# Prefetch in the PLE projection stage and staging of the projected rows for the last gating stage of a conv/retention/FFN block

A Trainium2 kernel in Tile, reviewed for correctness before it was run.

## The reference

~~~python
import jax, jax.numpy as jnp
from jax import lax
import numpy as np
D_MODEL = 1024
BATCH = 1
SEQ = 1024
DEPTH = 1
D_MIX = D_MODEL
D_CONV = D_MIX // 2
D_RET = D_MIX - D_CONV
N_RET_HEADS = 4
RET_HEAD_DIM = D_RET // N_RET_HEADS
CONV_WIDTH = 31
CHUNK = 128
D_FF = ((8 * D_MODEL // 3 + 255) // 256) * 256
D_PLE = 256
ROPE_BASE = 10000.0
EPS = 1e-6
D_IN = 2 * D_CONV + 4 * D_RET
kernel_name = "hymba_conformer_retention_block"
def rmsnorm(x, w):
    xf = x.astype(jnp.float32)
    y = xf * lax.rsqrt(jnp.mean(xf * xf, axis=-1, keepdims=True) + EPS)
    return (y * w.astype(jnp.float32)).astype(x.dtype)
def layernorm(x, w, b):
    xf = x.astype(jnp.float32)
    mu = jnp.mean(xf, axis=-1, keepdims=True)
    var = jnp.mean(jnp.square(xf - mu), axis=-1, keepdims=True)
    y = (xf - mu) * lax.rsqrt(var + EPS)
    return (y * w.astype(jnp.float32) + b.astype(jnp.float32)).astype(x.dtype)
def rotary(t, pos):
    half = t.shape[-1] // 2
    freqs = ROPE_BASE ** (-jnp.arange(half, dtype=jnp.float32) / half)
    ang = pos[:, None] * freqs[None, :]
    cos = jnp.cos(ang)[None, :, None, :]
    sin = jnp.sin(ang)[None, :, None, :]
    t1, t2 = t[..., :half], t[..., half:]
    return jnp.concatenate([t1 * cos - t2 * sin, t1 * sin + t2 * cos], axis=-1)
def conformer_conv(u_a, u_b, dw_w, dw_b, ln_w, ln_b):
    u = u_a * jax.nn.sigmoid(u_b)
    y = lax.conv_general_dilated(
        u, dw_w[:, None, :].astype(u.dtype), window_strides=(1,),
        padding=[(CONV_WIDTH - 1, 0)],
        dimension_numbers=("NWC", "WIO", "NWC"),
        feature_group_count=D_CONV)
    y = y + dw_b
    y = layernorm(y, ln_w, ln_b)
    return jax.nn.silu(y)
def chunkwise_retention(q, k, v):
    b, s, h, dh = q.shape
    nc = s // CHUNK
    log_g = jnp.log(1.0 - 2.0 ** (-5.0 - jnp.arange(h, dtype=jnp.float32)))
    idx = jnp.arange(CHUNK, dtype=jnp.float32)
    rel = idx[:, None] - idx[None, :]
    decay_in = jnp.where(rel >= 0, jnp.exp(log_g[:, None, None] * jnp.maximum(rel, 0.0)), 0.0)
    q_decay = jnp.exp(log_g[:, None] * (idx + 1.0))[None, :, :, None]
    k_decay = jnp.exp(log_g[:, None] * (CHUNK - 1.0 - idx))[None, :, :, None]
    chunk_decay = jnp.exp(log_g * CHUNK)[None, :, None, None]
    def to_chunks(t):
        return t.reshape(b, nc, CHUNK, h, dh).transpose(1, 0, 3, 2, 4)
    def step(state, qkv):
        qc, kc, vc = qkv
        scores = jnp.einsum("bhid,bhjd->bhij", qc, kc) * decay_in[None]
        inner = jnp.einsum("bhij,bhjd->bhid", scores, vc)
        cross = jnp.einsum("bhid,bhde->bhie", qc, state) * q_decay
        new_state = state * chunk_decay + jnp.einsum("bhjd,bhje->bhde", kc * k_decay, vc)
        return new_state, inner + cross
    state0 = jnp.zeros((b, h, dh, dh), jnp.float32)
    _, out = lax.scan(step, state0, (to_chunks(q), to_chunks(k), to_chunks(v)))
    return out.transpose(1, 0, 3, 2, 4).reshape(b, s, h, dh)
def retention_group(hq, hk, hv, hg):
    b, s, _ = hq.shape
    shp = (b, s, N_RET_HEADS, RET_HEAD_DIM)
    pos = jnp.arange(s, dtype=jnp.float32)
    q = rotary(hq.reshape(shp).astype(jnp.float32), pos)
    k = rotary(hk.reshape(shp).astype(jnp.float32), pos) * (RET_HEAD_DIM ** -0.5)
    v = hv.reshape(shp).astype(jnp.float32)
    o = chunkwise_retention(q, k, v)
    o = o * lax.rsqrt(jnp.mean(o * o, axis=-1, keepdims=True) + EPS)
    o = o.reshape(b, s, D_RET).astype(hg.dtype)
    return jax.nn.silu(hg) * o
def setup_inputs(seed: int = 0) -> dict:
    key = jax.random.key(seed)
    ks = jax.random.split(key, 20)
    f32 = jnp.float32
    def nrm(k, shape, scale):
        return jax.random.normal(k, shape, f32) * scale
    def gain(k, shape):
        return 1.0 + 0.01 * jax.random.normal(k, shape, f32)
    L = DEPTH
    return {
        "x": nrm(ks[0], (BATCH, SEQ, D_MODEL), 1.0),
        "p": nrm(ks[1], (DEPTH, BATCH, SEQ, D_PLE), 1.0),
        "mix_pre_norm": gain(ks[2], (L, D_MODEL)),
        "w_in": nrm(ks[3], (L, D_MODEL, D_IN), D_MODEL ** -0.5),
        "conv_dw_w": nrm(ks[4], (L, CONV_WIDTH, D_CONV), CONV_WIDTH ** -0.5),
        "conv_dw_b": nrm(ks[5], (L, D_CONV), 0.01),
        "conv_ln_w": gain(ks[6], (L, D_CONV)),
        "conv_ln_b": nrm(ks[7], (L, D_CONV), 0.01),
        "w_out": nrm(ks[8], (L, D_MIX, D_MODEL), D_MIX ** -0.5),
        "mix_post_norm": gain(ks[9], (L, D_MODEL)),
        "ffn_pre_norm": gain(ks[10], (L, D_MODEL)),
        "w_ffn_gate": nrm(ks[11], (L, D_MODEL, D_FF), D_MODEL ** -0.5),
        "w_ffn_up": nrm(ks[12], (L, D_MODEL, D_FF), D_MODEL ** -0.5),
        "w_ffn_down": nrm(ks[13], (L, D_FF, D_MODEL), D_FF ** -0.5),
        "ffn_post_norm": gain(ks[14], (L, D_MODEL)),
        "w_ple_gate": nrm(ks[15], (L, D_MODEL, D_MODEL), D_MODEL ** -0.5),
        "w_ple_proj": nrm(ks[16], (L, D_PLE, D_MODEL), D_PLE ** -0.5),
        "ple_post_norm": gain(ks[17], (L, D_MODEL)),
    }
def reference(x, p, mix_pre_norm, w_in, conv_dw_w, conv_dw_b, conv_ln_w, conv_ln_b,
              w_out, mix_post_norm, ffn_pre_norm, w_ffn_gate, w_ffn_up, w_ffn_down,
              ffn_post_norm, w_ple_gate, w_ple_proj, ple_post_norm):
    for i in range(DEPTH):
        h = rmsnorm(x, mix_pre_norm[i])
        u = h @ w_in[i]
        c0, c1 = D_CONV, 2 * D_CONV
        u_a, u_b = u[..., :c0], u[..., c0:c1]
        hq = u[..., c1:c1 + D_RET]
        hk = u[..., c1 + D_RET:c1 + 2 * D_RET]
        hv = u[..., c1 + 2 * D_RET:c1 + 3 * D_RET]
        hg = u[..., c1 + 3 * D_RET:]
        y_conv = conformer_conv(u_a, u_b, conv_dw_w[i], conv_dw_b[i], conv_ln_w[i], conv_ln_b[i])
        y_ret = retention_group(hq, hk, hv, hg)
        y = jnp.concatenate([y_conv, y_ret], axis=-1) @ w_out[i]
        x = x + rmsnorm(y, mix_post_norm[i])
        h = rmsnorm(x, ffn_pre_norm[i])
        f = (jax.nn.silu(h @ w_ffn_gate[i]) * (h @ w_ffn_up[i])) @ w_ffn_down[i]
        x = x + rmsnorm(f, ffn_post_norm[i])
        e = jax.nn.sigmoid(x @ w_ple_gate[i]) * (p[i].astype(x.dtype) @ w_ple_proj[i])
        x = x + rmsnorm(e, ple_post_norm[i])
    return x
_drawn_inputs = setup_inputs
def setup_inputs(seed=0):
    import zlib
    import numpy as np
    out = dict(_drawn_inputs(seed))
    spreads = {}
    factors = {'mix_pre_norm': 12.188,
     'conv_dw_b': 15.701,
     'conv_ln_w': 36.962,
     'conv_ln_b': 38.432,
     'mix_post_norm': 32.619,
     'ffn_pre_norm': 39.768,
     'ffn_post_norm': 175.449,
     'ple_post_norm': 200.0}
    for name, (base, spread) in spreads.items():
        noise = np.random.default_rng([zlib.crc32(name.encode()), seed]).standard_normal(out[name].shape)
        drawn = base * np.exp(spread * noise) if base else spread * noise
        out[name] = __import__('jax').numpy.asarray(drawn.astype(out[name].dtype))
    for name, factor in factors.items():
        out[name] = (out[name] * factor).astype(out[name].dtype)
    return out
~~~

## The kernel before

This version deadlocked:

~~~text
DeadlockException: Deadlock detected!
Tile raw_7606 (needed by I-7607, InstDMACopy from kernel.py::86) is waiting for a slot of tag 'raw' (without tag= or offset=, a tile's tag is its name) of pool 'wp' (bufs=2); all of that tag's slots are held by raw_7594, raw_7600.
Tile wh_7592 (needed by I-7596, InstTensorCopy from kernel.py::77) is waiting for a slot of tag 'wh' (without tag= or offset=, a tile's tag is its name) of pool 'wp' (bufs=4); all of that tag's slots are held by wh_7256, wh_7314, wh_7324, wh_7586.
Tile wbh_7924 (needed by I-7925, InstDMACopy from kernel.py::183) is waiting for a slot of tag 'wbh' (without tag= or offset=, a tile's tag is its name) of pool 'io' (bufs=1); all of that tag's slots are held by wbh_7584.
Tile tmp_7781 (needed by I-7782, InstActivation from kernel.py::568) is waiting for a slot of tag 'tmp' (without tag= or offset=, a tile's tag is its name) of pool 'io' (bufs=3); all of that tag's slots are held by tmp_7651, tmp_7699, tmp_7747.
Tile bb_7890 (needed by I-7891, InstMatmult from kernel.py::81) is waiting for a slot of tag 'bb' (without tag= or offset=, a tile's tag is its name) of pool 'ps_b' (bufs=4); all of that tag's slots are held by bb_7754, bb_7788, bb_7822, bb_7856.
If the tiles on a line above must be live at the same time, raise bufs= for their tag or give some of them another tag.
  line 631, in kernel: with tile.TileContext(nc) as tc:
~~~

~~~python
import math
from contextlib import ExitStack
import concourse.bass as bass
import concourse.tile as tile
from concourse import mybir
from concourse._compat import with_exitstack
F32 = mybir.dt.float32
F32R = mybir.dt.float32r
AF = mybir.ActivationFunctionType
ALU = mybir.AluOpType
P = 128
S = 1024
D = 1024
NT = S // P
KC = D // P
HALF = 512
NC = 4
NH = 4
TAPS = 31
DFF = 2816
NM = DFF // P
EPS = 1e-6
WARM = 15
GAMMA = [1.0 - 2.0 ** (-5.0 - h) for h in range(NH)]
V_CW = 0
V_CB = NC * TAPS
V_LW = V_CB + NC
V_LB = V_LW + NC
V_MW = V_LB + NC
V_N = V_MW + KC
C_ID = 0
C_TRI = P
C_GP = 2 * P
C_GK = C_GP + NH
C_GQ = C_GK + NH
C_GQ2 = C_GQ + NH
C_MH = C_GQ2 + NH
C_N = C_MH + NT
@with_exitstack
def block_kernel(ctx: ExitStack, tc: tile.TileContext, a, out):
    nc = tc.nc
    const = ctx.enter_context(tc.tile_pool(name="const", bufs=1))
    wp = ctx.enter_context(tc.tile_pool(name="wp", bufs=4))
    io = ctx.enter_context(tc.tile_pool(name="io", bufs=3))
    act = ctx.enter_context(tc.tile_pool(name="act", bufs=9))
    sm = ctx.enter_context(tc.tile_pool(name="sm", bufs=4))
    ps_b = ctx.enter_context(tc.tile_pool(name="ps_b", bufs=4, space=bass.MemoryType.PSUM))
    ps_m = ctx.enter_context(tc.tile_pool(name="ps_m", bufs=4, space=bass.MemoryType.PSUM))
    dram = ctx.enter_context(tc.tile_pool(name="dram", bufs=1, space=bass.MemoryType.DRAM))
    def bank(pool=None):
        pool = pool or ps_m
        nm = "bb" if pool is ps_b else "mb"
        return pool.tile([P, HALF], F32, name=nm, tag=nm)
    def tmp():
        return io.tile([P, HALF], F32, name="tmp", tag="tmp", bufs=3)
    def wb_half(name, c):
        w = io.tile([P, HALF], F32, name="wbh", tag="wbh", bufs=1)
        bcast_row(w, a[name][c * HALF:(c + 1) * HALF])
        return w
    def small(n=1, name="st", bufs=6):
        return sm.tile([P, n], F32, name=name, tag=f"{name}{n}", bufs=bufs)
    def slot(dt, name):
        return act.tile([P, 4 * S], dt, name=name, tag="act")
    def rows(t):
        return [t[:, i * S:(i + 1) * S] for i in range(4)]
    def halves(t):
        return t.rearrange("p (k x) -> p k x", k=KC)
    def f32(t):
        return t.bitcast(F32)
    cst = const.tile([P, C_N], F32, name="cst")
    vec = const.tile([P, V_N], F32, name="vec")
    junk = const.tile([P, HALF], F32, name="junk")
    ssa = const.tile([P, NT], F32, name="ssa")
    ident = cst[:, C_ID:C_ID + P]
    tri = cst[:, C_TRI:C_TRI + P]
    def split(dst_hi, dst_lo, src, pool_lo=False):
        nc.scalar.copy(out=dst_hi, in_=src)
        eng = nc.gpsimd if pool_lo else nc.vector
        eng.tensor_tensor(out=dst_lo, in0=src, in1=f32(dst_hi), op=ALU.subtract)
    def mm3(ps, sh, sl, mh, ml, first, last):
        nc.tensor.matmul(ps, lhsT=sh, rhs=mh, start=first, stop=False)
        nc.tensor.matmul(ps, lhsT=sh, rhs=ml, start=False, stop=False)
        nc.tensor.matmul(ps, lhsT=sl, rhs=mh, start=False, stop=last)
    def load_split(src, dst_hi, dst_lo, pool_lo=False):
        raw = wp.tile(list(src.shape), F32, name="raw", tag="raw", bufs=2)
        nc.sync.dma_start(out=raw, in_=src)
        split(dst_hi, dst_lo, raw, pool_lo)
    order = []
    A_BLOCK = {}
    def add_block(b):
        A_BLOCK[b] = len(order)
        order.append(a["w_in"][b])
    PROJ = []
    B_, K_, Q_, G_ = 4, 12, 8, 20
    for c in range(2):
        add_block(B_ + c)
        add_block(c)
        if c == 0:
            first_v = len(order)
            order += [a["w_v"][j] for j in range(4)]
    for h in range(NH):
        add_block(K_ + h)
        add_block(Q_ + h)
        if h < 2:
            PROJ.append(len(order))
            order += [a["p"][:, :, h * HALF:(h + 1) * HALF].rearrange("k p x -> p k x")] + [a["w_ple_proj"][n] for n in range(2)]
            add_block(B_ + h + 2)
            add_block(h + 2)
        elif h == 2:
            add_block(G_)
    for h in range(1, NH):
        add_block(G_ + h)
    n_pool = len(order)
    first_out = len(order)
    order += [a["w_out"][c, j] for c in range(2) for j in range(4)]
    first_gate = len(order)
    for m in range(NM):
        order += [a["w_gate"][m], a["w_up"][m]]
    NPAIR = NM // 2
    first_down = len(order)
    order += [a["w_down"][c, j] for c in range(2) for j in range(NPAIR)]
    first_ple = len(order)
    order += [a["w_ple_gate"][c, j] for c in range(2) for j in range(4)]
    early = slot(F32R, "early")
    units = {}
    made = [0]
    def buffers(i):
        if i < 2:
            r = rows(early)
            return r[2 * i], r[2 * i + 1]
        return [wp.tile([P, S], F32R, name="w" + n, tag="w" + n, bufs=4) for n in "hl"]
    def prepare(upto):
        while made[0] < min(upto, len(order)):
            i = made[0]
            src = order[i]
            with tc.high_priority(offset=400 if i > 5 else 0):
                hi, lo = [b.rearrange("p (k x) -> p k x", k=src.shape[1]) for b in buffers(i)]
                if i > 1:
                    load_split(src, hi, lo, pool_lo=5 < i < n_pool)
                else:
                    for k in (slice(0, 4), slice(4, KC)):
                        load_split(src[:, k, :], hi[:, k, :], lo[:, k, :])
            units[i] = hi, lo
            made[0] += 1
    def unit(i):
        prepare(i + 4)
        return units[i]
    def rsqrt_mean(ss, n, scale, bias=EPS):
        ms = small(n, "ms")
        nc.gpsimd.tensor_scalar(out=ms, in0=ss, scalar1=scale, scalar2=bias, op0=ALU.mult, op1=ALU.add)
        r = small(n, "rs")
        nc.gpsimd.tensor_tensor(out=r, in0=ms, in1=cst[:, C_MH:C_MH + n], op=ALU.pow)
        return r
    def sumsq(src, dst):
        ss = small(1, "ss")
        nc.scalar.activation(out=dst, in_=src, func=AF.Square, accum_out=ss)
        return ss
    def to_features(src, t, dst):
        c0 = (t % 4) * P
        for g in range(2):
            ps = bank()
            for j in range(4):
                k = 4 * g + j
                nc.tensor.transpose(ps[:, j * P:(j + 1) * P], src[:, k * P:(k + 1) * P], ident)
            split(dst[0][:, 4 * g:4 * g + 4, c0:c0 + P], dst[1][:, 4 * g:4 * g + 4, c0:c0 + P],
                  ps.rearrange("p (k x) -> p k x", k=4))
    def tile_mm(ps, parts, ws, t):
        cs = slice((t % 4) * P, (t % 4 + 1) * P)
        src_hi, src_lo = parts[t // 4]
        for j in range(4):
            hi, lo = ws[j]
            for i in range(2):
                k = 2 * j + i
                mm3(ps, src_hi[:, k, cs], src_lo[:, k, cs], hi[:, i, :], lo[:, i, :], k == 0, k == KC - 1)
    def block_mm(w, src):
        hi, lo = w
        ps = bank(ps_b)
        for k in range(KC):
            mm3(ps, hi[:, k, :], lo[:, k, :], src[0][:, k, :], src[1][:, k, :], k == 0, k == KC - 1)
        return ps
    HS = [slice(0, HALF), slice(HALF, S)]
    def bcast_row(dst, src):
        nc.sync.dma_start(out=dst, in_=src.partition_broadcast(P))
    R = [slot(F32R, f"R{i}") for i in range(4)]
    A = [slot(F32, f"A{i}") for i in range(3)]
    hs = [(halves(R[0]), halves(R[1])), (halves(R[2]), halves(R[3]))]
    yc = slot(F32, "yc")
    v = halves(A[0])
    cosT, sinT, *u_rows = rows(A[1])
    kT_, qT_, kd_, sg_ = rows(A[2])
    rb = wp.tile([P, S], F32, name="rb", tag="auxh", bufs=1)
    r8 = const.tile([P, NT], F32, name="r8")
    ones = u_rows[1][:, 0:P]
    nc.gpsimd.memset(ones, 1.0)
    nc.scalar.copy(out=junk[:, 0:1], in_=ones[:, 0:1])
    warm = bank()
    for _ in range(WARM):
        nc.tensor.matmul(warm[:, 0:P], lhsT=ones, rhs=ones, start=True, stop=True)
    nc.sync.dma_start(out=vec, in_=a["vec"])
    sq = rows(A[0])
    def square(k):
        nc.scalar.activation(out=sq[k % 4], in_=rows(yc)[k % 4], func=AF.Square)
        if k % 2:
            dst = kT_ if k == 1 else qT_
            nc.gpsimd.tensor_tensor(out=dst, in0=sq[k % 4 - 1], in1=sq[k % 4], op=ALU.add)
            if k > 1:
                nc.vector.tensor_tensor(out=kT_, in0=kT_, in1=qT_, op=ALU.add)
    for k in range(KC):
        xk = rows(yc)[k % 4]
        for h_ in HS if k == 0 else [slice(0, S)]:
            nc.sync.dma_start(out=xk[:, h_], in_=a["xT"][k][:, h_])
            if k == 0 and h_ is HS[0]:
                prepare(0)
        mw = vec[:, V_MW + k:V_MW + k + 1]
        for hf in range(2):
            hi, lo = hs[hf][0][:, k, :], hs[hf][1][:, k, :]
            nc.scalar.activation(out=hi, in_=xk[:, HS[hf]], func=AF.Copy, scale=mw)
            nc.vector.scalar_tensor_tensor(out=lo, in0=xk[:, HS[hf]], scalar=mw, in1=f32(hi),
                                           op0=ALU.mult, op1=ALU.subtract)
        if k < 2:
            prepare(k + 1)
        if k > 0:
            square(k - 1)
        if k == 2:
            nc.sync.dma_start(out=cst, in_=a["cst"])
        if k > 4:
            prepare(k - 2)
    square(KC - 1)
    prepare(6)
    nc.sync.dma_start(out=cosT, in_=a["cosT"])
    nc.sync.dma_start(out=sinT, in_=a["sinT"])
    def row_scales():
        ss = bank()
        for t in range(NT):
            nc.tensor.matmul(ss[:, t:t + 1], lhsT=kT_[:, t * P:(t + 1) * P], rhs=ones[:, 0:1], start=True, stop=True)
        ms = small(NT, "ms")
        nc.vector.tensor_scalar(out=ms, in0=ss[:, 0:NT], scalar1=1.0 / D, scalar2=EPS, op0=ALU.mult, op1=ALU.add)
        nc.gpsimd.tensor_tensor(out=r8, in0=ms, in1=cst[:, C_MH:C_MH + NT], op=ALU.pow)
        for t in range(NT):
            nc.vector.tensor_scalar(out=kd_[:, t * P:(t + 1) * P], in0=ident, scalar1=r8[:, t:t + 1], scalar2=None,
                                    op0=ALU.mult)
        yield
        for hf in range(2):
            ps = bank()
            nc.tensor.matmul(ps, lhsT=ones, rhs=kd_[:, HS[hf]], start=True, stop=True)
            nc.scalar.copy(out=rb[:, HS[hf]], in_=ps)
    yrow = rows(yc) + [None] * NH
    wv = [unit(first_v + j) for j in range(4)]
    def v_tile(t):
        ps = bank(ps_m if t < 1 else ps_b)
        tile_mm(ps, hs, wv, t)
        nc.scalar.activation(out=v[:, t, :], in_=ps, func=AF.Copy, scale=r8[:, t:t + 1])
    taps = []
    chains = []
    def step(n=4):
        for _ in range(min(n, len(taps))):
            taps.pop(0)()
        for c in list(chains):
            if next(c, c) is c:
                chains.remove(c)
    def glu(c):
        u = u_rows[c % 2]
        wb_, wa = unit(A_BLOCK[B_ + c]), unit(A_BLOCK[c])
        if c == 0:
            acc = [bank(ps_b) for _ in range(4)]
            for k in range(KC):
                for n in range(4):
                    w, h_ = (wb_, wa)[n // 2], hs[n % 2]
                    mm3(acc[n], w[0][:, k, :], w[1][:, k, :], h_[0][:, k, :], h_[1][:, k, :], k == 0, k == KC - 1)
            scales = row_scales()
            next(scales)
            v_tile(0)
            next(scales, None)
        for hf in range(2):
            m = tmp()
            nc.vector.tensor_tensor(out=m, in0=acc[hf] if c == 0 else block_mm(wb_, hs[hf]), in1=rb[:, HS[hf]], op=ALU.mult)
            nc.scalar.activation(out=sg_[:, HS[hf]], in_=m, func=AF.Sigmoid)
            nc.gpsimd.tensor_tensor(out=sg_[:, HS[hf]], in0=sg_[:, HS[hf]], in1=rb[:, HS[hf]], op=ALU.mult)
            step()
        for hf in range(2):
            nc.vector.tensor_tensor(out=u[:, HS[hf]], in0=acc[2 + hf] if c == 0 else block_mm(wa, hs[hf]),
                                    in1=sg_[:, HS[hf]], op=ALU.mult)
            if hf == 0:
                step()
        def tap(s):
            j = V_CW + c * TAPS + 30 - s
            if s == 0:
                nc.vector.tensor_scalar(out=yrow[c], in0=u, scalar1=vec[:, j:j + 1],
                                        scalar2=vec[:, V_CB + c:V_CB + c + 1], op0=ALU.mult, op1=ALU.add)
            else:
                nc.vector.scalar_tensor_tensor(out=yrow[c][:, s:], in0=u[:, :S - s], scalar=vec[:, j:j + 1],
                                               in1=yrow[c][:, s:], op0=ALU.mult, op1=ALU.add)
        taps.extend((lambda s=s: tap(s)) for s in range(TAPS))
        step()
    def rotary(b, dst, then=None):
        w = unit(A_BLOCK[b])
        for hf in range(2):
            ps = block_mm(w, hs[hf])
            m1, m2 = tmp(), tmp()
            nc.vector.tensor_tensor(out=m1, in0=ps, in1=cosT[:, HS[hf]], op=ALU.mult)
            nc.vector.tensor_tensor(out=m2[0:64, :], in0=ps[64:128, :], in1=sinT[64:128, HS[hf]], op=ALU.mult)
            nc.vector.tensor_tensor(out=m2[64:128, :], in0=ps[0:64, :], in1=sinT[0:64, HS[hf]], op=ALU.mult)
            nc.gpsimd.tensor_tensor(out=dst[:, HS[hf]], in0=m1, in1=m2, op=ALU.add)
            if hf == 1 and then is not None:
                chains.append(then)
            step()
    def retention(h, kT, qT):
        hd = slice(h * P, (h + 1) * P)
        kd = kd_.rearrange("p (c x) -> p c x", c=NT)
        for hf in range(2):
            pt = bank()
            for j in range(4):
                c = 4 * hf + j
                nc.tensor.transpose(pt[:, j * P:(j + 1) * P], kT[:, c * P:(c + 1) * P], ident)
            nc.scalar.activation(out=kd[:, 4 * hf:4 * hf + 4, :], in_=pt.rearrange("p (c x) -> p c x", c=4),
                                 func=AF.Copy, scale=cst[:, C_GK + h:C_GK + h + 1])
        yield
        state = None
        ons = []
        for hf in range(2):
            st_ps = bank()
            kv_ps = bank()
            for j in range(4):
                c = 4 * hf + j
                cs = slice(c * P, (c + 1) * P)
                js = slice(j * P, (j + 1) * P)
                nc.tensor.matmul(st_ps[:, js], lhsT=kT[:, cs], rhs=qT[:, cs], start=True, stop=True)
                if c < NT - 1:
                    nc.tensor.matmul(kv_ps[:, js], lhsT=kd[:, c, :], rhs=v[:, c, hd], start=True, stop=True)
            yield
            o_ps = bank()
            ss = small(4, "so")
            for j in range(4):
                c = 4 * hf + j
                cs = slice(c * P, (c + 1) * P)
                js = slice(j * P, (j + 1) * P)
                pT = sm.tile([P, P], F32, name="pT", tag="pT", bufs=2)
                nc.vector.scalar_tensor_tensor(out=pT, in0=st_ps[:, js], scalar=cst[:, C_GP + h:C_GP + h + 1],
                                               in1=tri, op0=ALU.mult, op1=ALU.mult)
                nc.tensor.matmul(o_ps[:, js], lhsT=pT, rhs=v[:, c, hd], start=True, stop=c == 0)
                if c > 0:
                    nc.tensor.matmul(o_ps[:, js], lhsT=qT[:, cs], rhs=state, start=False, stop=True)
                if c < NT - 1:
                    new = sm.tile([P, P], F32, name="state", tag="state", bufs=2)
                    if c == 0:
                        nc.vector.tensor_copy(out=new, in_=kv_ps[:, js])
                    else:
                        nc.vector.scalar_tensor_tensor(out=new, in0=state, scalar=float(GAMMA[h] ** P),
                                                       in1=kv_ps[:, js], op0=ALU.mult, op1=ALU.add)
                    state = new
                nc.scalar.activation(out=junk[:, js], in_=o_ps[:, js], func=AF.Square, accum_out=ss[:, j:j + 1])
            ms = small(4, "ms")
            nc.gpsimd.tensor_scalar(out=ms, in0=ss, scalar1=cst[:, C_GQ2 + h:C_GQ2 + h + 1], scalar2=EPS,
                                    op0=ALU.mult, op1=ALU.add)
            r = small(4, "rs")
            nc.gpsimd.tensor_tensor(out=r, in0=ms, in1=cst[:, C_MH:C_MH + 4], op=ALU.pow)
            r2 = small(4, "r2")
            nc.gpsimd.tensor_scalar(out=r2, in0=r, scalar1=cst[:, C_GQ + h:C_GQ + h + 1], scalar2=None, op0=ALU.mult)
            on = tmp()
            for j in range(4):
                js = slice(j * P, (j + 1) * P)
                nc.scalar.activation(out=on[:, js], in_=o_ps[:, js], func=AF.Copy, scale=r2[:, j:j + 1])
            ons.append(on)
            yield
        for hf in range(2):
            pt = bank()
            for j in range(4):
                js = slice(j * P, (j + 1) * P)
                nc.tensor.transpose(pt[:, js], ons[hf][:, js], ident)
            nc.scalar.copy(out=yrow[NC + h][:, HS[hf]], in_=pt)
            yield
    def conv_norm():
        nt = u_rows + [cosT, sinT]
        for t in range(NT):
            ps = bank()
            for c in range(NC):
                nc.tensor.transpose(ps[:, c * P:(c + 1) * P], yrow[c][:, t * P:(t + 1) * P], ident)
            bs = small(6, "bs")
            nc.vector.bn_stats(out=bs, in_=ps)
            mv = small(2, "mv")
            nc.vector.bn_aggr(out=mv, in_=bs)
            r = rsqrt_mean(mv[:, 1:2], 1, 1.0)
            nc.vector.tensor_scalar(out=nt[t // 2][:, HS[t % 2]], in0=ps, scalar1=mv[:, 0:1], scalar2=r,
                                    op0=ALU.subtract, op1=ALU.mult)
            if t in (1, 3, 5):
                yield
        for hf in range(2):
            for c in range(NC):
                ps = bank()
                for t in range(4 * hf, 4 * hf + 4):
                    o = (t % 2) * HALF + c * P
                    nc.tensor.transpose(ps[:, (t % 4) * P:(t % 4 + 1) * P], nt[t // 2][:, o:o + P], ident)
                nc.scalar.activation(out=yrow[c][:, HS[hf]], in_=ps, func=AF.Silu, scale=vec[:, V_LW + c:V_LW + c + 1],
                                     bias=vec[:, V_LB + c:V_LB + c + 1])
            yield
    def gate(h, hf, late=False):
        s_ = tmp()
        nc.vector.tensor_tensor(out=s_, in0=block_mm(unit(A_BLOCK[G_ + h]), hs[hf]), in1=rb[:, HS[hf]], op=ALU.mult)
        nc.scalar.activation(out=s_, in_=s_, func=AF.Silu)
        step()
        yh = yrow[NC + h][:, HS[hf]]
        def mult():
            nc.vector.tensor_tensor(out=yh, in0=yh, in1=s_, op=ALU.mult)
        if late:
            return mult
        mult()
    pe_d = dram.tile([2, S, HALF], F32, name="pe_d")
    def project(hf):
        ph, pl = unit(PROJ[hf])
        for n in range(2):
            wh_, wl_ = unit(PROJ[hf] + 1 + n)
            for t in range(4):
                cs = slice(t * P, (t + 1) * P)
                ps = bank(ps_b)
                for k in range(2):
                    mm3(ps, ph[:, k, cs], pl[:, k, cs], wh_[:, k, :], wl_[:, k, :], k == 0, k == 1)
                o = tmp()
                nc.scalar.copy(out=o, in_=ps)
                nc.sync.dma_start(out=pe_d[n][(4 * hf + t) * P:(4 * hf + t + 1) * P, :], in_=o)
                if t % 2:
                    step()
    def y_split(hf):
        hi, lo = hs[hf]
        for k in list(range(NC, KC)) + list(range(NC)):
            split(hi[:, k, :], lo[:, k, :], yrow[k][:, HS[hf]])
    glu(0)
    yh = slot(F32, "yh")
    yrow[NC:] = rows(yh)
    for tab in (cosT, sinT):
        nc.gpsimd.tensor_tensor(out=tab, in0=tab, in1=rb, op=ALU.mult)
    for t in range(1, NT):
        v_tile(t)
        step()
    glu(1)
    for h in range(NH):
        kT = kT_ if h < 3 else sg_
        rotary(K_ + h, kT)
        rotary(Q_ + h, qT_, retention(h, kT, qT_))
        if h < 2:
            project(h)
            glu(h + 2)
        elif h == 2:
            for hf in range(2):
                gate(0, hf)
    step(len(taps))
    chains.append(conv_norm())
    gate(1, 0)
    gate(2, 0)
    mult = gate(3, 0, late=True)
    gate(1, 1)
    gate(2, 1)
    mult()
    y_split(0)
    gate(3, 1)
    assert not chains and not taps
    y_split(1)
    x1_d = dram.tile([S, D], F32, name="x1_d")
    y0 = halves(A[0])
    x_rows = rows(A[1])
    *hn_rows, wb2 = rows(A[2])
    bcast_row(wb2, a["ffn_pre"])
    def half0(t, ps, dst, wb):
        nc.gpsimd.tensor_scalar(out=ssa[:, t:t + 1], in0=sumsq(ps, junk), scalar1=1.0 / D, scalar2=EPS,
                                op0=ALU.mult, op1=ALU.add)
        nc.vector.tensor_tensor(out=dst, in0=ps, in1=wb, op=ALU.mult)
    def half1(t, ps, y_, wb, x, out=None):
        ss = sumsq(ps, junk)
        d = tmp()
        nc.vector.tensor_tensor(out=d, in0=ps, in1=wb, op=ALU.mult)
        r = rsqrt_mean(ss, 1, 1.0 / D, ssa[:, t:t + 1])
        for c, s_ in enumerate((y_, d)):
            nc.vector.scalar_tensor_tensor(out=x[:, HS[c]], in0=s_, scalar=r, in1=x[:, HS[c]],
                                           op0=ALU.mult, op1=ALU.add)
            if out is not None:
                nc.sync.dma_start(out=out[:, HS[c]], in_=x[:, HS[c]])
    wb = wb_half("mix_post", 0)
    w = [unit(first_out + j) for j in range(4)]
    for t in range(NT):
        ps = bank(ps_b)
        tile_mm(ps, hs, w, t)
        half0(t, ps, y0[:, t, :], wb)
    R += [slot(F32R, "R4"), slot(F32R, "R5")]
    h2 = [(halves(R[4]), halves(R[5])), (halves(R[0]), halves(R[1]))]
    late = []
    wb = wb_half("mix_post", 1)
    w = [unit(first_out + 4 + j) for j in range(4)]
    for t in range(NT):
        ps = bank(ps_b)
        tile_mm(ps, hs, w, t)
        x1, hn = x_rows[t % 2], hn_rows[t % 3]
        nc.sync.dma_start(out=x1, in_=a["x"][t * P:(t + 1) * P, :])
        half1(t, ps, y0[:, t, :], wb, x1)
        nc.sync.dma_start(out=x1_d[t * P:(t + 1) * P, :], in_=x1)
        r = rsqrt_mean(sumsq(x1, hn), 1, 1.0 / D)
        nc.vector.scalar_tensor_tensor(out=hn, in0=x1, scalar=r, in1=wb2, op0=ALU.mult, op1=ALU.mult)
        late.append((hn, t, h2[t // 4]))
        if t > 1:
            to_features(*late.pop(0))
    A += [slot(F32, "A3"), slot(F32, "A4")]
    fr = [r for t in A for r in rows(t)]
    fr += [wp.tile([P, S], F32, name="aux" + n, tag="aux" + n, bufs=1) for n in "hl"]
    def swiglu(m, hf):
        s_ = tmp()
        nc.scalar.activation(out=s_, in_=block_mm(unit(first_gate + 2 * m), h2[hf]), func=AF.Silu)
        nc.vector.tensor_tensor(out=fr[m][:, HS[hf]], in0=block_mm(unit(first_gate + 2 * m + 1), h2[hf]),
                                in1=s_, op=ALU.mult)
    for m, hf in [(0, 0), (1, 0), (0, 1), (1, 1)] + [(m, hf) for m in range(2, NM) for hf in range(2)]:
        swiglu(m, hf)
        if late:
            to_features(*late.pop(0))
    fs = [R[4], R[5], R[0]]
    y4 = halves(slot(F32, "y4"))
    TAIL = 2
    LAG = 3
    x2 = rows(A[3]) + rows(A[4])
    for c in range(2):
        wb = wb_half("ffn_post", c)
        acc = [bank(ps_b if t % 2 else ps_m) for t in range(NT)]
        ready = []
        for j in range(NPAIR):
            s_ = rows(fs[(c * NPAIR + j) % 3])
            for i in range(2):
                split(s_[i], s_[2 + i], fr[2 * j + i])
            w = unit(first_down + c * NPAIR + j)
            ready.append((s_, w))
            def part(t, j, i):
                s_, (hi, lo) = ready[j]
                cs = slice(t * P, (t + 1) * P)
                mm3(acc[t], s_[i][:, cs], s_[2 + i][:, cs], hi[:, i, :], lo[:, i, :],
                    j == 0 and i == 0, j == NPAIR - 1 and i == 1)
            if j < NPAIR - TAIL:
                for i in range(2):
                    for t in [0, 2, 4, 6, 1, 3, 5, 7]:
                        part(t, j, i)
            if c == 1 and j == 5:
                x2T = [(halves(slot(F32R, "R6")), halves(slot(F32R, "R7")))]
        if c == 1:
            free = fs[(2 * NPAIR - 3) % 3]
            x2T.append(tuple(halves(r) for r in fs if r is not free))
            for t in range(NT):
                nc.sync.dma_start(out=x2[t], in_=x1_d[t * P:(t + 1) * P, :])
        for t in range(NT):
            for j in range(NPAIR - TAIL, NPAIR):
                for i in range(2):
                    part(t, j, i)
            if c == 0:
                half0(t, acc[t], y4[:, t, :], wb)
            else:
                half1(t, acc[t], y4[:, t, :], wb, x2[t])
                late.append((x2[t], t, x2T[t // 4]))
                if t > LAG - 1:
                    to_features(*late.pop(0))
    while late and late[0][1] < 4:
        to_features(*late.pop(0))
    e0 = y4
    for c in range(2):
        wb = wb_half("ple_post", c)
        w = [unit(first_ple + 4 * c + j) for j in range(4)]
        for t in range(NT):
            ts_ = slice(t * P, (t + 1) * P)
            ps = bank(ps_b)
            tile_mm(ps, x2T, w, t)
            pe = wp.tile([P, HALF], F32, name="pe", tag="raw", bufs=2)
            nc.sync.dma_start(out=pe, in_=pe_d[c][ts_, :])
            if late:
                to_features(*late.pop(0))
            sg = tmp()
            nc.scalar.activation(out=sg, in_=ps, func=AF.Sigmoid)
            nc.vector.tensor_tensor(out=sg, in0=pe, in1=sg, op=ALU.mult)
            if c == 0:
                half0(t, sg, e0[:, t, :], wb)
            else:
                half1(t, sg, e0[:, t, :], wb, x2[t], out[t * P:(t + 1) * P, :])
def _constants():
    import numpy as np
    half = 64
    ex = (-np.arange(half, dtype=np.float32) / np.float32(half)).astype(np.float64)
    fr = np.power(10000.0, ex).astype(np.float32)
    ang = (np.arange(S, dtype=np.float32)[:, None] * fr[None, :]).astype(np.float64).T
    cos, sin = np.cos(ang), np.sin(ang)
    cosT = np.concatenate([cos, cos], 0).astype(np.float32)
    sinT = np.concatenate([sin, -sin], 0).astype(np.float32)
    c = np.zeros((P, C_N), np.float64)
    c[:, C_ID:C_ID + P] = np.eye(P)
    j = np.arange(P)
    c[:, C_TRI:C_TRI + P] = (j[:, None] <= j[None, :])
    scale = P ** -0.5
    for h in range(NH):
        lg = math.log(GAMMA[h])
        c[:, C_GP + h] = scale * np.exp(-lg * (j + 1))
        c[:, C_GK + h] = scale * np.exp(lg * (P - 1 - j))
        c[:, C_GQ + h] = np.exp(lg * (j + 1))
        c[:, C_GQ2 + h] = np.exp(2 * lg * (j + 1)) / P
    c[:, C_MH:C_MH + NT] = -0.5
    return c.astype(np.float32), cosT, sinT
def _layout(i):
    import numpy as np
    g = {k: np.asarray(v) for k, v in i.items()}
    def cols(w, n):
        k, m = w.shape
        return np.ascontiguousarray(w.reshape(k // P, P, m // n, n).transpose(2, 1, 0, 3))
    def pairs(w, n=2):
        k = w.shape[0]
        return np.ascontiguousarray(w.reshape(k // 256, 2, P, n, HALF).transpose(3, 0, 2, 1, 4))
    def chan(v):
        return v.reshape(NC, P).T
    cw = g["conv_dw_w"][0].T.reshape(NC, P, TAPS).transpose(1, 0, 2).reshape(P, NC * TAPS)
    vec = np.concatenate([cw, chan(g["conv_dw_b"][0]), chan(g["conv_ln_w"][0]), chan(g["conv_ln_b"][0]),
                          g["mix_pre_norm"][0].reshape(KC, P).T], 1)
    cst, cosT, sinT = _constants()
    return {
        "x": g["x"][0], "xT": g["x"][0].T.reshape(KC, P, S), "p": np.ascontiguousarray(g["p"][0, 0].T.reshape(2, P, S)), "w_in": cols(g["w_in"][0], P), "w_v": pairs(np.ascontiguousarray(g["w_in"][0][:, 2048:2560]), 1)[0],
        "vec": np.ascontiguousarray(vec),
        "w_out": pairs(g["w_out"][0]), "w_gate": cols(g["w_ffn_gate"][0], P), "w_up": cols(g["w_ffn_up"][0], P),
        "w_down": pairs(g["w_ffn_down"][0]), "w_ple_gate": pairs(g["w_ple_gate"][0]),
        "w_ple_proj": pairs(g["w_ple_proj"][0])[:, 0], "mix_post": g["mix_post_norm"][0],
        "ffn_pre": g["ffn_pre_norm"][0], "ffn_post": g["ffn_post_norm"][0], "ple_post": g["ple_post_norm"][0],
        "cst": cst, "cosT": cosT, "sinT": sinT,
    }
def kernel(**inputs):
    import numpy as np
    import concourse.bacc as bacc
    from concourse.bass_utils import run_bass_kernel_spmd
    nc = bacc.Bacc("TRN2", target_bir_lowering=False, num_devices=1)
    arrays, aps = {}, {}
    for name, v in _layout(inputs).items():
        v = np.ascontiguousarray(v)
        arrays[f"in_{name}"] = v
        aps[name] = nc.dram_tensor(f"in_{name}", v.shape, mybir.dt.from_np(v.dtype), kind="ExternalInput").ap()
    out = nc.dram_tensor("out_0", (S, D), F32, kind="ExternalOutput").ap()
    with tile.TileContext(nc) as tc:
        block_kernel(tc, aps, out)
    r = run_bass_kernel_spmd(nc, [arrays], core_ids=[0])
    return r.results[0]["out_0"].reshape(1, S, D)
~~~

## The change

The change removes the slot cycle in which the PLE rows shared the two-slot `raw` tag with the weight loader. The eight `[P, HALF]` PLE row tiles now live in one 16 KiB `act` slot, `pes`, requested when three of the FFN activation tiles become dead. `project` now asks only for the three units it consumes, leaving later weight blocks to be fetched by the following `glu`.

~~~diff
--- before.py
+++ after.py
@@ -405,11 +405,12 @@
             return mult
         mult()
     pe_d = dram.tile([2, S, HALF], F32, name="pe_d")
     def project(hf):
-        ph, pl = unit(PROJ[hf])
+        prepare(PROJ[hf] + 3)
+        ph, pl = units[PROJ[hf]]
         for n in range(2):
-            wh_, wl_ = unit(PROJ[hf] + 1 + n)
+            wh_, wl_ = units[PROJ[hf] + 1 + n]
             for t in range(4):
                 cs = slice(t * P, (t + 1) * P)
                 ps = bank(ps_b)
                 for k in range(2):
@@ -533,8 +534,9 @@
                     for t in [0, 2, 4, 6, 1, 3, 5, 7]:
                         part(t, j, i)
             if c == 1 and j == 5:
                 x2T = [(halves(slot(F32R, "R6")), halves(slot(F32R, "R7")))]
+                pes = [q[:, i * HALF:(i + 1) * HALF] for q in [slot(F32, "pes")] for i in range(NT)]
         if c == 1:
             free = fs[(2 * NPAIR - 3) % 3]
             x2T.append(tuple(halves(r) for r in fs if r is not free))
             for t in range(NT):
@@ -559,9 +561,9 @@
         for t in range(NT):
             ts_ = slice(t * P, (t + 1) * P)
             ps = bank(ps_b)
             tile_mm(ps, x2T, w, t)
-            pe = wp.tile([P, HALF], F32, name="pe", tag="raw", bufs=2)
+            pe = pes[t]
             nc.sync.dma_start(out=pe, in_=pe_d[c][ts_, :])
             if late:
                 to_features(*late.pop(0))
             sg = tmp()
~~~

## The check

The check is the build for the chip, then a run in the instruction-level simulator with its race detector on. The run must end, and the outputs must be finite and agree with the reference within bounds. The ways it can end:

A. it passes
B. a data race: two accesses to the same memory (SBUF, PSUM or DRAM) that nothing orders, a PSUM bank conflict among them
C. a semaphore race: a wait that different increments can meet, or an increment or clear that is not ordered with a wait and can change what the wait sees
D. deadlock or hang: instructions wait on each other for ever, whether the build finds the cycle, the simulator stops, or the run times out
E. NaN or inf turns up in an output or on the way
F. wrong values: finite, but they differ from the reference by more than the check allows
G. a read of memory that was never written or still holds another tile's data, or an access out of bounds
H. the build refuses the kernel: no space, an operand or instruction that the hardware rules do not allow, or a check of the builder such as low-precision accumulation
I. the chip stops the program with an error

## The review, before the run

**The old cycle.** At the PLE stage, `unit(first_ple + 1..3)` loads units +4, +5 and +6 before any matmul of `c == 0`. Their `raw` tiles fill both slots, since their splits need `wh` slots that free only after all eight `tile_mm` calls. `pe` queued behind them on `raw`. Three `sg` tiles then held `tmp`, four banks held `bb`, and `wbh` stayed taken. Every line of the report fits this one chain.

After the change `pe = pes[t]` needs no `raw` slot. `sg` drains, banks return, all eight `tile_mm` run, and units +4 to +7 get their slots. For `c == 1`, `unit(first_ple + 4)` loads the last unit and `wbh` frees after `half0(7)`. In `half1`, `sg` and `d` use three `tmp` slots, and `d(1)` waits only for `sg(0)`, which has no backward dependence.

**`act` slots (bufs=9).** This is the place that deserves the least trust.
- Entering the down projection, the live tiles are A0–A4, R4, R5, R0 and y4, which is nine.
- With `c == 1`, `fr[0..3]` are last read at j=1, `fr[4..7]` at j=3 and `fr[8..11]` at j=5. A0, A1 and A2 therefore free exactly three slots.
- R6, R7 and `pes` take those three. A3 and A4 become `x2`; R4 and R0 become `x2T[1]`; R5 is dead after j=8.
- First writes come in the order R6, R7 (`to_features` of tile 0), then `pes`, so the tag order holds.

**`pes` layout.** 8 × 512 = 4096 = 4*S columns, fully covered. The `c == 1` DMA into `pes[t]` overwrites what the `c == 0` multiply read; it is the same tile, so the hazard is tracked.

**`project`.** `rotary(Q_ + h)` already calls `prepare` up to PROJ+3, so `prepare(PROJ[hf] + 3)` does nothing and all three units exist. `glu` then loads PROJ+3 to PROJ+6 into slots of finished units. The order within each tag is unchanged, so no new cycle appears.

**`pe_d`.** n × hf × t covers both column halves and all 1024 rows before the first read. It is a pool tile, so write-before-read is ordered.

**Tail reuse.** `TAIL = 2` keeps fs[2]=R0 and fs[0]=R4 live. `to_features` of tile 4 first writes them at t=7, after `part(7, …)`. Tiles 5, 6 and 7 follow during `c == 0`, t=0..2, before `tile_mm` reaches them.

**Deferred work.**
- The 31 taps of c=0 finish in the `v_tile` loop. Those of c=1 and c=2 finish in `project(0)` and `project(1)`, and those of c=3 in `rotary(K_ + 3)`. `u_rows[c % 2]` is never overwritten early.
- Retention has seven yields. Head 2 has passed its fifth step before `rotary(Q_ + 3)` rewrites `qT_`, and `sg_` serves as kT for head 3.
- Head 3 writes its first half in the step of `gate(1, 1)`, before the late `mult()`. `conv_norm` ends in `gate(3, 1)`, so the assertion holds.

**PSUM.** `o_ps` packs four start/accumulate groups in one bank. A reordered `start` would clear another group's written-bits, but Tile keeps same-bank accesses of one tensor in order. Elsewhere an accumulating group has a bank to itself, and the transposes here never accumulate.

**Space.** About 212,576 B per partition by count against about 212,800 usable. Tags and maximum tile sizes are unchanged from a version that reached scheduling.

**Numerics.**
- Decay factoring (`C_GP`, `C_GK`, `C_GQ`, `C_GQ2`) matches the reference, as do the rotary signs and the tap index `30 - s`.
- `ssa` carries mean plus EPS between column halves and is rewritten only after use.
- Three-term F32R products keep near-fp32 accuracy. Power inputs are positive.

**Race, semaphore, operand rules.** No hand-made semaphores. The new DMA and multiply use plain F32 `[128, 512]` operands.

Chances: A 0.85, B 0.02, C 0.01, D 0.05, E 0.01, F 0.03, G 0.01, H 0.02, I 0.00.
Forecast: A

## The result

The version passed the check.

## Why

**The cycle that was there.** In code order, `c == 0` of the PLE stage first writes `wbh`. It then builds `w = [unit(first_ple + j) for j in range(4)]`, and only after that enters the `t` loop with its `pe` tiles. `unit(i)` calls `prepare(i + 4)`. The down projection had already made units up to +2, so `unit(first_ple)` makes +3 and the other three calls make +4, +5 and +6.

The report's numbers fit. `wh_7586` follows `wbh_7584` and belongs to +3, and `wh_7592` belongs to +4. `raw_7594`, `raw_7600` and `raw_7606` belong to +4, +5 and +6.

The last numbers count out too. `bb_7754`, `bb_7788`, `bb_7822`, `bb_7856` and `bb_7890` are 34 apart, and `wbh_7924` of `c == 1` is 34 after the last of them. They are therefore the banks of t=3 to t=7. The four `tmp` numbers are spaced 48, 48 and 34, because t=0 to t=2 also run `to_features`; `tmp_7781` is the `sg` of t=3.

The chain closes as follows:
- The first `pe` waits on `raw`, behind `raw_7606`, which waits for the slots of +4 and +5.
- The split of +4 waits for a `wh` slot held by units that every `tile_mm` up to t=7 reads.
- The matmul of t=7 waits for a bank.
- The bank of t=3 waits for its `sg`, which waits for a `tmp` slot held by the `sg` of t=0 to t=2.
- Those three wait for `pe`.

**What cuts it.** `pe = pes[t]` takes the row out of `raw`. The multiply by `pe`, which `half0` needs before it can release `sg`, now waits for no `raw` slot: its row comes by a DMA from `pe_d`. The units +4 to +6 may still wait for `wh`, but nothing in `c == 0` waits for them.

**The new `act` slot.** Entering the down projection, R0, R4, R5, A0 to A4 and `y4` are nine tiles for `bufs=9`. At `c == 1`, the line `split(s_[i], s_[2 + i], fr[2 * j + i])` reads `fr[0..11]` for the last time by j=5. That retires A0, A1 and A2 for R6, R7 and `pes`. R6 and R7 are first written by `to_features` of tile 0, before any `pe` DMA, so the order within the tag agrees with the slots.

**Reuse of `pes[t]` at `c == 1`.** The second DMA overwrites bytes that the first multiply read. Both accesses are to one pool tile, so Tile orders them. Eight slices of 512 columns fill the 4096 columns exactly, so no two rows overlap.

**`project`.** `A_BLOCK[Q_ + h]` is `PROJ[h] - 1`, so `rotary` has already prepared through `PROJ[h] + 2`. `prepare(PROJ[hf] + 3)` adds nothing. The next loads move into `glu`, in unchanged order.

**A slip that would have broken it.** By the review's count only a few hundred bytes per partition remain. A separate `pe` tag with even one 2,048-byte buffer would exceed that, and the build would be expected to refuse it (not run).

**Not settled.** The two edits were run only together. All five lines of the report belong to the PLE stage, so nothing shown says that the `project` edit was needed. No error margins or timings are shown.

## On a chip

The pass does not show the output error on silicon. The Trainium skill's "ScalarE: Activation LUTs" page gives sigmoid a generation budget of 40 ULP and says that table results are not fp32-exact. Nothing shown gives the chip's accuracy for the F32R products or the GpSimd `pow`.

## The review in hindsight

The forecast was right. The deciding step was tracing the old report to the `raw` tag and seeing that `pe = pes[t]` removes the wait on `raw` that closed the chain. The second was counting nine live `act` tiles and finding that A0, A1 and A2 retire by j=5, exactly enough for R6, R7 and `pes`. The space count also adds up line by line.

One detail is short. The review says that `glu` "then loads PROJ+3 to PROJ+6". `wb_, wa = unit(A_BLOCK[B_ + c]), unit(A_BLOCK[c])` makes two calls, and the second also prepares PROJ+7. That is a fifth unit against four `wh` slots. Its `wh` slot comes free with an earlier unit's matmuls, which do not depend on it, so the conclusion stands, but this wait should have been closed explicitly.

## What to carry to other kernels

When a prefetcher and a consumer's scratch tile share a tag, check whether the prefetched tiles can fill every slot while they wait for work that the scratch tile itself must finish. Giving the scratch tile another home cuts the cycle only if a slot of that home comes free without waiting for the scratch tile's own work. Count the live tiles of the new tag at the scratch tile's first write, and name the last reader of each tile that has to retire.
